# A change to a kernel

A Trainium2 kernel in raw Bass. Each change is traced through the code before it is run; then its result is given, and at the end why.

## The inputs

From the reference program:

~~~python
D_MODEL = 1024
BATCH = 1
SEQ = 256
DEPTH = 2
N_MIXERS = 2
N_A = (DEPTH + N_MIXERS - 1) // N_MIXERS
N_B = DEPTH // N_MIXERS
RWKV_HEAD = 64
RWKV_HEADS = D_MODEL // RWKV_HEAD
D_DECAY_LORA = max(32, int(round(1.8 * D_MODEL ** 0.5 / 32)) * 32)
D_AAA_LORA = max(32, int(round(1.8 * D_MODEL ** 0.5 / 32)) * 32)
D_MV_LORA = max(32, int(round(1.3 * D_MODEL ** 0.5 / 32)) * 32)
D_GATE_LORA = max(32, int(round(0.6 * D_MODEL ** 0.8 / 32)) * 32)
GN_EPS = RWKV_HEAD * 1e-5
ATT_HEADS = 16
ATT_HEAD_DIM = D_MODEL // ATT_HEADS
KV_LATENT = 128
IDX_HEADS = 8
IDX_DIM = 64
TOPK_MAX = 256
TOPK_DIV = 4
Q_BLOCK = 128
DSA_PROJ = ATT_HEADS * ATT_HEAD_DIM + KV_LATENT + IDX_HEADS * IDX_DIM + IDX_DIM + IDX_HEADS
REL_BUCKETS = 32
REL_MAX_DIST = 128
FFN_HIDDEN = -(-8 * D_MODEL // (3 * 256)) * 256
DEEPNORM_ALPHA = (2 * DEPTH) ** 0.25
DEEPNORM_BETA = (8 * DEPTH) ** -0.25
LN_EPS = 1e-5
DEPTH_2 = 4
N_MIXERS_2 = 3
N_FOX_LAYERS = (DEPTH_2 + 2) // 3
def setup_inputs(seed=0):
    out = dict(first_inputs(seed))
    for name, value in second_inputs(seed + 1).items():
        if name != "x":
            out[name + "_2"] = value
    return out
def setup_inputs(seed=0):
    import zlib
    import numpy as np
    out = dict(_drawn_inputs(seed))
    spreads = {}
    factors = {'rwkv_w1': 5.678,
     'rwkv_w2': 6.048,
     'rwkv_a1': 2.706,
     'rwkv_a2': 2.688,
     'rwkv_k_k': 5.525,
     'rwkv_k_a': 3.451,
     'rwkv_lnx_g': 4.338,
     'rwkv_lnx_b': 4.184,
     'dsa_kv_norm': 6.44,
     'fox_q_gain_2': 8.0,
     'fox_k_gain_2': 8.0,
     'gla_o_gain_2': 4.555,
     'gdn_o_gain_2': 5.702}
    for name, (base, spread) in spreads.items():
        noise = np.random.default_rng([zlib.crc32(name.encode()), seed]).standard_normal(out[name].shape)
        drawn = base * np.exp(spread * noise) if base else spread * noise
        out[name] = jnp.asarray(drawn.astype(out[name].dtype))
    for name, factor in factors.items():
        out[name] = (out[name] * factor).astype(out[name].dtype)
    return out
~~~

## The kernel

This version passes the check below. Parts that the changes do not touch are left out, as marked.

~~~python
from contextlib import ExitStack, contextmanager
import numpy as np
import concourse.bass as bass
from concourse import mybir
F32 = mybir.dt.float32
F32R = mybir.dt.float32r
U32 = mybir.dt.uint32
ALU = mybir.AluOpType
ACT = mybir.ActivationFunctionType
AX_X = mybir.AxisListType.X
P = 128
T = 256
NT = T // P
# ... lines 14 to 208 left out
        def sem(what):
            if what not in sems:
                sems[what] = nc.alloc_semaphore(f"{name}_{what}", num=self.numbers.pop(0))
            return sems[what]
# ... lines 213 to 221 left out
        self.eng, self.sem, self.n = eng, sem, 0
# ... lines 223 to 233 left out
class Ada:
    def __init__(self, core, at, items, sums, turn, turn_at=0):
        self.core, self.items = core, items
        self.sums = core.ps[:, sums, :]
        self.turned = core.ps[:, turn, turn_at:turn_at + 4 * len(items)]
        self.part = [core.place("ada_part", [P, COLS], at + 2048 * i) for i in range(min(2, len(items)))]
    def pe_sums(self, pe, sem, n):
# ... lines 241 to 244 left out
        for c in core.mod[l, b]:
            pe.wait_ge(core.wsem[c["slot"]], core.landed(c))
            for j in range(c["nk"]):
                k = c["k0"] + j
                r = core.nc.tensor.matmul(self.sums[32 * j:32 * j + 32, :], core.condz[:, k, :],
                                          core.raw[:, c["slot"], j, :], start=(k < KG), stop=(k >= KG))
            r.then_inc(core.direct, 1)
    def pe_turn(self, pe, sem, n):
        core = self.core
        pe.wait_ge(sem("ada_part"), n + 1)
        for j in range(COLS // P):
            r = core.nc.tensor.matmul(self.turned[:, 4 * n + j:4 * n + j + 1], self.part[n % 2][:, j * P:j * P + P],
                                      core.c("ones")[:, 0:1], start=True, stop=True)
        r.then_inc(sem("ada_turn"), 1)
    def act_part(self, act, sem, n):
# ... lines 260 to 264 left out
        core.nc.scalar.copy(self.part[n % 2][:, :], self.sums).then_inc(sem("ada_part"), 1)
    def dve_cols(self, dve, sem):
# ... lines 267 to 270 left out
        while n < len(self.items):
# ... lines 272 to 276 left out
            core.nc.vector.scalar_tensor_tensor(core.modc[:, l, nb * b:nb * b + w], self.turned[:, nb * n:nb * n + w], one(b),
# ... lines 278 to 430 left out
    def pe(self, pe, sem, between=None):
# ... lines 432 to 473 left out
class Norm:
# ... lines 475 to 478 left out
        st = core.place("nstat", [P, 64], at)
# ... lines 480 to 529 left out
    def squares(self, act, sem):
        for t in range(NT):
            act.wait_ge(self.xdone(sem), NT + t + 1)
            self.core.nc.scalar.activation(self.dump[:, t, :], self.core.x[:, t, :], ACT.Square, accum_out=self.ss[:, t:t + 1]).then_inc(self.s(sem, "ss"), 1)
# ... lines 534 to 582 left out
class LnRms(Norm):
    def __init__(self, core, tag, out, name, ln, scale, at, after):
        super().__init__(core, tag, out, name, at + 8192)
        self.ln, self.scale, self.after = ln, scale, after
# ... lines 587 to 603 left out
    def act(self, act, sem):
# ... lines 605 to 609 left out
        for t in range(NT):
            self.core.nc.scalar.activation(self.dump[:, t, :], self.core.x[:, t, :], ACT.Square, accum_out=self.ss[:, t:t + 1]).then_inc(self.s(sem, "ss"), 1)
# ... lines 612 to 639 left out
    def __init__(self, core, tag, out, name, ln, mod, at, after=None):
        super().__init__(core, tag, out, name, at + 16384)
        self.ln, self.mod, self.after = ln, mod, after
# ... lines 643 to 723 left out
class Rest:
    def __init__(self, core, norm, dst, side, scaled, silu=None):
        self.core, self.norm, self.dst, self.side, self.scaled, self.silu = core, norm, dst, side, scaled, silu
        self.split, self.job = norm.split, norm.job
# ... lines 728 to 730 left out
    def bank(self, n, t):
        return self.norm.out.bank(n, t)
    def pe(self, pe, sem):
        core, s, x = self.core, self.split, self.norm
# ... lines 735 to 741 left out
    def act(self, act, sem):
        self.norm.act(act, sem)
        if self.scaled:
            act.wait_ge(self.norm.s(sem, "rms"), 1)
        at = 0
        for n, blk in enumerate(self.job):
# ... lines 748 to 751 left out
            for t in range(NT):
                scale = self.norm.rs[:, t:t + 1] if self.scaled else 1.0
# ... lines 754 to 761 left out
    def dve(self, dve, sem):
        self.norm.dve(dve, sem)
# ... lines 764 to 766 left out
    def pool(self, pool, sem):
        self.norm.pool(pool, sem)
        self.run("pool", 0, pool, sem)
class Gated:
    def __init__(self, core, norm, gh, gl, at):
        self.core, self.norm, self.hi, self.lo = core, norm, gh, gl
        self.split, self.job, self.nb = norm.split, norm.job, len(norm.job)
        self.act_s = core.place("ffn_s", [P, 2, NT, T], at)
        self.h_s = core.place("ffn_h", [P, 2, NT, T], at + 4096)
    def bank(self, n, t):
        return self.core.ps[:, self.norm.out.bank(n, t), :]
# ... lines 778 to 786 left out
    def pe(self, pe, sem):
        core, s, x = self.core, self.split, self.norm
# ... lines 789 to 799 left out
    def act(self, act, sem):
# ... lines 801 to 804 left out
        self.norm.act(act, sem)
# ... lines 806 to 816 left out
    def dve(self, dve, sem):
# ... lines 818 to 822 left out
        self.norm.dve(dve, sem)
# ... lines 824 to 878 left out
    def pe(self, pe, sem, between=None):
# ... lines 880 to 898 left out
def stage_seam(core, before, name, scale, at, dst, side, silu=None, ahead=None):
# ... lines 900 to 934 left out
def stage_ffn(core, l, before, name, dst, side, scale=None, at=None, silu=None, ahead=None, bias=None):
# ... lines 936 to 945 left out
    if scale is None:
        norm = Ln(core, "n", back, name, (l, 1), (l + 1, SH1, SC1), lead, ln)
    else:
        norm = LnRms(core, "n", back, name, (l, 1), scale, at, ln)
    body = Rest(core, norm, dst, side, scale is not None, silu)
    with core.stage(f"{prev}_{name}") as (block, sem):
        @block.sync
        def _(sp):
# ... lines 954 to 957 left out
            norm.sync(sp, sem)
# ... lines 959 to 1096 left out
    kk, rows, st = w["kk"], w["rows"], w["st"]
# ... lines 1098 to 1202 left out
def stage_rwkv_prepare(core, m, w, items):
# ... lines 1204 to 1208 left out
    with core.stage("rwkv_prepare") as (block, sem):
# ... lines 1210 to 1213 left out
        def _(pe):
# ... lines 1215 to 1220 left out
            pe.wait_ge(sem("exps"), 2)
# ... lines 1222 to 1225 left out
            pe.wait_ge(sem("exps"), 3)
# ... lines 1227 to 1230 left out
        def _(act):
            act.wait_ge(sem("cum"), 2)
            for t in range(NT):
# ... lines 1234 to 1236 left out
                nc.scalar.activation(ep[:, t, :], c_in, ACT.Exp).then_inc(sem("exps"), 1)
                nc.scalar.activation(en[:, t, :], c_in, ACT.Exp, scale=-1.0).then_inc(sem("exps"), 1)
                nc.scalar.activation(ex[:, t, :], c_ex, ACT.Exp).then_inc(sem("exps"), 1)
# ... lines 1240 to 1248 left out
        def _(dve):
# ... lines 1250 to 1253 left out
            for t in range(NT):
                dve.wait_ge(sem("exps"), 3 * t + 3)
# ... lines 1256 to 1261 left out
class MidMemory:
    def __init__(self, core, m, w):
# ... lines 1264 to 1266 left out
        self.turned = core.place("turned", [P, 2 * NT, KD, 2, P], at)
# ... lines 1268 to 1280 left out
def stage_rwkv_mid(core, m, w, items):
    nc, ps = core.nc, core.ps
    mm = MidMemory(core, m, w)
    gram, turned, kgram, low, up, state = mm.gram, mm.turned, mm.kgram, mm.low, mm.up, mm.state
# ... lines 1285 to 1299 left out
    with core.stage("rwkv_mid") as (block, sem):
# ... lines 1301 to 1308 left out
        def _(pe):
# ... lines 1310 to 1318 left out
            def turn(u):
                t, p = units[u]
                if u >= 2:
                    pe.wait_ge(sem("turned"), u - 1)
# ... lines 1323 to 1325 left out
            def grams(u, i, done):
                t, p = units[u]
                for x in range(2):
                    ch = slice(64 * x, 64 * x + 64)
                    r = nc.tensor.matmul(ps[:, pair_bank(u) + x, i * T:i * T + T], turned[ch, 2 + t, p, i, :],
                                         turned[ch, 1 - t, p, :, :].rearrange("p a t -> p (a t)"), start=True, stop=True)
                r.then_inc(sem(done), 1)
            def b_grams(u):
                pe.wait_ge(sem("turned"), u + 1)
# ... lines 1335 to 1387 left out
            def rhs_state(q):
                r_ = rounds[q][1]
                pe.wait_ge(sem("state"), 2 * r_ + 2)
                for i in range(4):
                    r = nc.tensor.matmul(ps[:, r_, P * i:P * i + P], turned[:, 0, 4 * r_ + i, 0, :], state[:, 4 * r_ + i, :], start=True, stop=True)
# ... lines 1393 to 1400 left out
            def y(q):
                t, r_ = rounds[q]
                pe.wait_ge(sem("sa"), q + 1)
                for j in range(8):
                    if t and j % 2 == 0:
                        nc.tensor.matmul(ps[:, r_, 64 * j:64 * j + P], turned[:, 0, 4 * r_ + j // 2, 1, :], state[:, 4 * r_ + j // 2, :], start=True, stop=False)
# ... lines 1407 to 1476 left out
        def _(act):
# ... lines 1478 to 1505 left out
            for u, (t, p) in enumerate(units):
                act.wait_ge(sem("turn"), u + 1)
                nc.scalar.copy(turned[:, slots(t), p, :, :].rearrange("p i a t -> p i (a t)"),
                               ps[:, u % 2, :].rearrange("p (i t) -> p i t", i=2)).then_inc(sem("turned"), 1)
# ... lines 1510 to 1724 left out
class BiasTable:
# ... lines 1726 to 1737 left out
    def store(self, pool, sem):
        a, gpsimd = self.core.a, self.core.nc.gpsimd
        pool.wait_ge(sem("u"), 1)
        gpsimd.dma_start(a["bias_row"], self.u).then_inc(sem("row"), 16)
        pool.wait_ge(sem("row"), 16)
# ... lines 1743 to 1746 left out
def stage_dsa_prepare(core, w, items):
    nc, a, ps = core.nc, core.a, core.ps
    proj, st, ckv, kdup = w["proj"], w["st"], w["ckv"], w["kdup"]
# ... lines 1750 to 1752 left out
    with core.stage("dsa_prepare") as (block, sem):
# ... lines 1754 to 1780 left out
        def _(act):
            for t in range(NT):
                nc.scalar.activation(ckv[:, t, :], proj[:, t, c_kv:c_kv + LAT], ACT.Square, accum_out=st[:, t:t + 1]).then_inc(sem("ss"), 1)
# ... lines 1784 to 1883 left out
def stage_dsa_attend(core, w, items):
# ... lines 1885 to 1888 left out
    with core.stage("dsa_attend") as (block, sem):
# ... lines 1890 to 1945 left out
        def _(dve):
            def top(n):
# ... lines 1948 to 1953 left out
                for j in range(4):
                    nc.vector.tensor_tensor_reduce(out=lg[:, n % 2, j, 0:nk],
                                                   in0=ps[:, 2 * (n % 2) + j // 2, (j % 2) * T:(j % 2) * T + nk],
                                                   in1=bm[:, n % 2, j, 0:nk], scale=1.0, scalar=-3.0e38,
                                                   op0=ALU.add, op1=ALU.max, accum_out=mx[:, 4 * n + j:4 * n + j + 1]).then_inc(sem("max"), 1)
# ... lines 1959 to 1984 left out
        def _(act):
            def exps(n):
                t, g = units[n]
                nk = P * (t + 1)
                act.wait_ge(sem("nmax"), n + 1)
                for j in range(4):
                    nc.scalar.activation(lg[:, n % 2, j, 0:nk], lg[:, n % 2, j, 0:nk], ACT.Exp,
                                         bias=mx[:, 32 + 4 * n + j:33 + 4 * n + j],
                                         accum_out=sm[:, 4 * n + j:4 * n + j + 1]).then_inc(sem("exp"), 1)
            exps(0)
            for n in range(len(units)):
                if n + 1 < len(units):
                    exps(n + 1)
# ... lines 1998 to 2037 left out
def fox_sides(core, w, i):
    nc, a, ps = core.nc, core.a, core.ps
    st, sq, gains, fb, lf, tmp = w["st"], w["sq"], w["gains"], w["fb"], w["lf"], w["tmp"]
# ... lines 2041 to 2093 left out
    def squares(s):
        def fn(act, sem):
# ... lines 2096 to 2102 left out
            nc.scalar.activation(sq[:, :, :], qk[s], ACT.Square).then_inc(sem("sq"), 1)
        return fn
    def sums(s):
        def fn(dve, sem):
            dve.wait_ge(sem("sq"), s + 1)
            nc.vector.reduce_sum(st[:, 16 * s:16 * s + 16], by_head(sq), axis=AX_X).then_inc(sem("sums"), 1)
            dve.wait_ge(sem("sums"), s + 1)
# ... lines 2110 to 2125 left out
    def norm(s):
        def fn(dve, sem):
# ... lines 2128 to 2130 left out
            nc.vector.tensor_tensor(x, x, bc_in(rn, P), ALU.mult).then_inc(sem("norm"), 1)
        return fn
    def turn(s):
        def fn(pe, sem):
            pe.wait_ge(sem("norm"), s + 1)
# ... lines 2136 to 2145 left out
    def turned(s):
# ... lines 2147 to 2154 left out
    for s in range(2):
        side["act", 2 + 2 * s] = squares(s)
        side["dve", 3 + 2 * s] = sums(s)
        side["dve", 4 + 2 * s] = norm(s)
        side["pe", 5 + 2 * s] = turn(s)
        side["act", 5 + 2 * s] = turned(s)
    return side
class FoxMix(Mixer):
# ... lines 2163 to 2222 left out
    def act(self, act, sem, split):
# ... lines 2224 to 2226 left out
        for n, (t, g) in enumerate(self.units):
            act.wait_ge(sem("nmax"), n + 1)
            for j in range(4):
                nk = P * (t + 1)
                nc.scalar.activation(lg[:, n, j, 0:nk], lg[:, n, j, 0:nk], ACT.Exp, bias=mx[:, 16 + 4 * n + j:17 + 4 * n + j],
                                     accum_out=sm[:, 4 * n + j:4 * n + j + 1]).then_inc(sem("exp"), 1)
# ... lines 2233 to 2244 left out
    def dve(self, dve, sem, split):
        nc, w = self.core.nc, self.w
        lg, mx, sm, o = w["lg"], w["mx"], w["sm"], w["o"]
        def top(n):
            t, g = self.units[n]
            dve.wait_ge(sem("logits"), n + 1)
            for j in range(4):
                nc.vector.tensor_tensor_reduce(out=lg[:, n, j, 0:P * (t + 1)], in0=self.cell(n, j), in1=w[f"gate{t}"][:, 4 * g + j, :],
                                               scale=1.0, scalar=-3.0e38, op0=ALU.add, op1=ALU.max,
                                               accum_out=mx[:, 4 * n + j:4 * n + j + 1]).then_inc(sem("max"), 1)
# ... lines 2255 to 2282 left out
def fox(core, layer, i, before):
# ... lines 2284 to 2302 left out
    w["sq"] = core.place("sq", [P, NT, D], at)
# ... lines 2304 to 2312 left out
LH = 4
LV = 256
GLA_N = 3 * D + 16
def gla_sides(core, w, i):
# ... lines 2317 to 2377 left out
            nc.vector.scalar_tensor_tensor(la[:, t, :], ps[:, 5 + t, :], 0.0, tmp[:, t, :], ALU.min, ALU.subtract).then_inc(sem("la"), 1)
    @on("pe", 4)
    def _(pe, sem):
        for t in range(NT):
            pe.wait_ge(sem("la"), t + 1)
            nc.tensor.matmul(ps[:, (4, 7)[t], :], core.c("cum_in"), la[:, t, :], start=True, stop=True).then_inc(sem("cum"), 1)
        for h in range(LH):
            nc.tensor.matmul(ps[:, 5, h:h + 1], la[:, 0, h * P:h * P + P], core.c("half1"), start=True, stop=False)
            r = nc.tensor.matmul(ps[:, 5, h:h + 1], la[:, 1, h * P:h * P + P], core.c("half0"), start=False, stop=True)
        r.then_inc(sem("across"), 1)
    @on("act", 4)
    def _(act, sem):
        for t in range(NT):
            act.wait_ge(sem("cum"), t + 1)
            nc.scalar.activation(ep[:, t, :], ps[:, (4, 7)[t], :], ACT.Exp, scale=1.0 / 16).then_inc(sem("exps"), 1)
            nc.scalar.activation(en[:, t, :], ps[:, (4, 7)[t], :], ACT.Exp, scale=-1.0 / 16).then_inc(sem("exps"), 1)
        act.wait_ge(sem("across"), 1)
        nc.scalar.activation(w["across"][:, :], ps[:, 5, 0:LH], ACT.Exp, scale=1.0 / 16).then_inc(sem("across_e"), 1)
    @on("dve", 4)
    def _(dve, sem):
        dve.wait_ge(sem("taken"), 3 * NT)
        for t in range(NT):
            dve.wait_ge(sem("exps"), 2 * t + 2)
            nc.vector.scalar_tensor_tensor(q[:, t, :], q[:, t, :], float(P ** -0.5), ep[:, t, :], ALU.mult, ALU.mult).then_inc(sem("fold"), 1)
            nc.vector.tensor_tensor(k[:, t, :], k[:, t, :], en[:, t, :], ALU.mult).then_inc(sem("fold"), 1)
    @on("pe", 5)
    def _(pe, sem):
        pe.wait_ge(sem("fold"), 4)
        pe.wait_ge(sem("across_e"), 1)
        for b in range(LH):
            for j in range(2):
                for t in range(NT):
                    c = 2 * (b % 2) + j
                    r = nc.tensor.transpose(ps[:, 4 + b, j * T + t * P:j * T + t * P + P], (q, k)[b // 2][:, t, c * P:c * P + P], core.c("ident"))
            r.then_inc(sem("qk_turn"), 1)
    @on("act", 5)
    def _(act, sem):
        for b in range(LH):
            act.wait_ge(sem("qk_turn"), b + 1)
            nc.scalar.copy((qt, kt)[b // 2][:, 2 * (b % 2):2 * (b % 2) + 2, :], ps[:, 4 + b, :].rearrange("p (k t) -> p k t", t=T)).then_inc(sem("qk_out"), 1)
    return side
class GlaMix(Mixer):
    def __init__(self, core, w):
        self.core, self.w = core, w
        self.y = Tiles(core, w["o"], (0, 4))
    def values(self, pe, sem, t):
        w = self.w
        for h in range(LH):
            out = self.core.ps[:, 2 + 2 * t + h // 2, (h % 2) * LV:(h % 2) * LV + LV]
            r = self.core.nc.tensor.matmul(out, w["at"][:, t, h, :], w["v"][:, t, h * LV:h * LV + LV], start=True, stop=not t)
            if t:
                r = self.core.nc.tensor.matmul(out, w["qt"][:, h, t * P:t * P + P], w["state"][:, h, :], start=False, stop=True)
        r.then_inc(sem("o_mm"), 1)
    def pe(self, pe, sem, out):
        nc, ps, w = self.core.nc, self.core.ps, self.w
        for t in range(NT):
            tok = slice(t * P, t * P + P)
            for h in range(LH):
                r = nc.tensor.matmul(ps[:, t, h * P:h * P + P], w["kt"][:, h, tok], w["qt"][:, h, tok], start=True, stop=True)
            r.then_inc(sem("gram"), 1)
        for h in range(LH):
            r = nc.tensor.matmul(ps[:, 6 + h // 2, (h % 2) * LV:(h % 2) * LV + LV], w["k"][:, 0, h * P:h * P + P],
                                 w["v"][:, 0, h * LV:h * LV + LV], start=True, stop=True)
        r.then_inc(sem("state_mm"), 1)
        pe.wait_ge(sem("at"), 1)
        self.values(pe, sem, 0)
        pe.wait_ge(sem("at"), 2)
        pe.wait_ge(sem("state"), 2)
        self.values(pe, sem, 1)
        self.core.keep_warm(4, 6)
        pe.wait_ge(sem("oz"), 2)
        self.y.turn(pe, sem, 0)
        out.part(pe, sem, 0, 0)
        out.part(pe, sem, 1, 0)
        pe.wait_ge(sem("oz"), 4)
        self.y.turn(pe, sem, 1)
        out.part(pe, sem, 2, 0)
    def act(self, act, sem, split):
        nc, ps, w = self.core.nc, self.core.ps, self.w
        def squares(t):
            act.wait_ge(sem("o_mm"), t + 1)
            for h in range(LH):
                nc.scalar.activation(w["sq"][:, t, h, :], ps[:, 2 + 2 * t + h // 2, (h % 2) * LV:(h % 2) * LV + LV], ACT.Square,
                                     accum_out=w["st"][:, LH * t + h:LH * t + h + 1]).then_inc(sem("sq"), 1)
        split.act(act, 3)
        squares(0)
        squares(1)
        for t in range(NT):
            for h in range(2):
                self.y.high(act, sem, t, h)
    def dve(self, dve, sem, split):
        nc, ps, w = self.core.nc, self.core.ps, self.w
        st, z, o = w["st"], w["z"], w["o"]
        def mean(t):
            dve.wait_ge(sem("sq"), LH * (t + 1))
            nc.vector.tensor_scalar(st[:, 8 + LH * t:8 + LH * t + LH], st[:, LH * t:LH * t + LH], 1.0 / LV, RMS_EPS, ALU.mult, ALU.add).then_inc(sem("ms_o"), 1)
        def scaled(t):
            dve.wait_ge(sem("rstd_o"), t + 1)
            dve.wait_ge(sem("gz"), t + 1)
            for c in range(2):
                for h in (2 * c, 2 * c + 1):
                    cols = slice(h * LV, h * LV + LV)
                    r = nc.vector.scalar_tensor_tensor(o[:, t, cols], ps[:, 2 + 2 * t + c, (h % 2) * LV:(h % 2) * LV + LV],
                                                       st[:, 8 + LH * t + h:9 + LH * t + h], z[:, t, cols], ALU.mult, ALU.mult)
                r.then_inc(sem("oz"), 1)
        nc.vector.memset(w["at"][:, :, :, :], 0.0).then_inc(sem("zero"), 1)
        dve.wait_ge(sem("zero"), 1)
        for t in range(NT):
            dve.wait_ge(sem("gram"), t + 1)
            nc.vector.copy_predicated(w["at"][:, t, :, :], bc_out(self.core.c("tri"), LH).bitcast(U32),
                                      ps[:, t, :].rearrange("p (h t) -> p h t", t=P)).then_inc(sem("at"), 1)
        dve.wait_ge(sem("state_mm"), 1)
        for c in range(2):
            nc.vector.tensor_tensor(w["state"][:, 2 * c:2 * c + 2, :], ps[:, 6 + c, :].rearrange("p (h d) -> p h d", d=LV),
                                    bc_in(w["across"][:, 2 * c:2 * c + 2], LV), ALU.mult).then_inc(sem("state"), 1)
        for t in range(NT):
            x = z[:, t, :].rearrange("p (h j) -> p h j", j=LV)
            nc.vector.tensor_tensor(x, x, bc_out(w["rows"][:, :], LH), ALU.mult).then_inc(sem("gz"), 1)
        mean(0)
        split.dve(dve, 3)
        scaled(0)
        mean(1)
        self.y.low(dve, sem, 0, 0)
        self.y.low(dve, sem, 0, 1)
        scaled(1)
        self.y.low(dve, sem, 1, 0)
        self.y.low(dve, sem, 1, 1)
    def pool(self, pool, sem):
        st = self.w["st"]
        for t in range(NT):
            four = slice(8 + LH * t, 8 + LH * t + LH)
            pool.wait_ge(sem("ms_o"), t + 1)
            self.core.nc.gpsimd.tensor_tensor(st[:, four], st[:, four], self.core.c("mhalf")[:, 0:LH], ALU.pow).then_inc(sem("rstd_o"), 1)
def gla(core, layer, i, before):
    at = core.s0
    w = {}
    def put(name, shape):
        nonlocal at
        w[name] = core.place(name, shape, at)
        at += -(-int(np.prod(shape[1:])) * 4 // 32) * 32
    put("proj", [P, NT, GLA_N])
    put("o", [P, NT, D])
    proj, wide = w["proj"], in_width(GLA_N)
    c0 = 0
    for name, n in (("gl", 16), ("q", COLS), ("k", COLS), ("v", D), ("z", D)):
        w[name] = proj[:, :, c0:c0 + n]
        c0 += n
    def dst(b, t):
        return proj[:, t, b * wide:min(b * wide + wide, GLA_N)]
    for name, shape in (("glt", [33, T]), ("up", [33, COLS]), ("la", [P, NT, COLS]), ("tmp", [P, NT, COLS]), ("ep", [P, NT, COLS]),
                        ("en", [P, NT, COLS]), ("across", [P, LH]), ("qt", [P, LH, T]), ("kt", [P, LH, T])):
        put(name, shape)
    put("rows", [P, LV])
    part = at
    assert at + SOURCE_BYTES <= core.s1
    scale = core.cols[:, NORM_W + layer * KD:NORM_W + layer * KD + KD]
    stage_seam(core, before, f"gla_in{i}", scale, at, dst, gla_sides(core, w, i), 16 + 2 * COLS + D, f"gla_out{i}")
    at = part
    for name, shape in (("at", [P, NT, LH, P]), ("state", [P, LH, LV]), ("sq", [P, NT, LH, LV]), ("st", [P, 16])):
        put(name, shape)
    assert at <= core.s1
    return f"gla_out{i}", GlaMix(core, w)
QH = 4
VH = 8
CONV_N = 2 * QH * P + VH * P
GDN_N = CONV_N + VH * P + 2 * VH
CK = CONV_N // P
def gdn_sides(core, w, i):
    nc, ps = core.nc, core.ps
    u, ut, acc = w["u"], w["ut"], w["acc"]
    side = {}
    def turn(pe, sem, c):
        pe.wait_ge(sem("taken"), NT * (c + 2))
        if c:
            pe.wait_ge(sem("ut"), 2 * c)
        for b in range(2):
            for j in range(2):
                for t in range(NT):
# ... lines 2556 to 2558 left out
    def turned(act, sem, c):
# ... lines 2560 to 2609 left out
    def also(eng, n, fn):
        before = side.get((eng, n))
        def both(e, sem):
            if before is not None:
                before(e, sem)
            fn(e, sem)
        side[eng, n] = both
    for c in range(3):
        side["pe", c + 2] = step("pe", c, turn, (back,))
        side["act", c + 2] = step("act", c, turned, (silu, backed))
        if c < 2:
            side["dve", c + 2] = lambda dve, sem, c=c: conv(dve, sem, c)
    a, ab, st, g, sc, vec, sq = core.a, w["ab"], w["st"], w["g"], w["sc"], w["vec"], w["sq"]
    am, qk, rows = w["am"], w["qk"], w["row_bc"]
    small = lambda at: ps[:, 7, at:at + NT * VH].rearrange("p (i h) -> p i h", h=VH)
    by_head = lambda x: x.rearrange("p (h j) -> p h j", j=P)
    def vectors(sp, sem):
        sp.dma_start(vec[:, 0, :], a["gdn_a_log_2"][i:i + 1, :].broadcast_to([P, VH])).then_inc(sem("vec"), 16)
        sp.dma_start(vec[:, 1, :], a["gdn_dt_bias_2"][i:i + 1, :].broadcast_to([P, VH])).then_inc(sem("vec"), 16)
        sp.dma_start(w["rows"][:, :], a["gdn_o_gain_2"][i:i + 1, :].broadcast_to([P, P])).then_inc(sem("gain"), 16)
    def softplus(dve, sem):
        v = nc.vector
        dve.wait_ge(sem("vec"), 32)
        dve.wait_ge(sem("taken"), NT)
        v.tensor_tensor(sc[:, 0, :, :], ab[:, :, 0:VH], bc_out(vec[:, 1, :], NT), ALU.add).then_inc(sem("a"), 1)
        dve.wait_ge(sem("a"), 1)
        v.tensor_scalar(sc[:, 1, :, :], sc[:, 0, :, :], -1.0, None, ALU.mult).then_inc(sem("a"), 1)
        dve.wait_ge(sem("a"), 2)
        v.tensor_tensor(sc[:, 1, :, :], sc[:, 1, :, :], sc[:, 0, :, :], ALU.max).then_inc(sem("abs"), 1)
        v.tensor_scalar(sc[:, 2, :, :], sc[:, 0, :, :], 0.0, None, ALU.max).then_inc(sem("a"), 1)
    def logs(act, sem):
        act.wait_ge(sem("taken"), NT)
        nc.scalar.activation(w["beta"][:, :, :], ab[:, :, VH:2 * VH], ACT.Sigmoid).then_inc(sem("beta"), 1)
        act.wait_ge(sem("vec"), 32)
        act.wait_ge(sem("a"), 1)
        nc.scalar.activation(vec[:, 0, :], vec[:, 0, :], ACT.Exp).then_inc(sem("ea"), 1)
        act.wait_ge(sem("abs"), 1)
        nc.scalar.activation(sc[:, 1, :, :], sc[:, 1, :, :], ACT.Exp, scale=-1.0).then_inc(sem("e"), 1)
        act.wait_ge(sem("e"), 1)
        nc.scalar.activation(sc[:, 1, :, :], sc[:, 1, :, :], ACT.Ln, bias=core.c("ones")[:, 0:1]).then_inc(sem("e"), 1)
    def gate(dve, sem):
        v = nc.vector
        dve.wait_ge(sem("e"), 2)
        dve.wait_ge(sem("a"), 3)
        v.tensor_tensor(sc[:, 2, :, :], sc[:, 2, :, :], sc[:, 1, :, :], ALU.add).then_inc(sem("a"), 1)
        dve.wait_ge(sem("ea"), 1)
        dve.wait_ge(sem("a"), 4)
        v.scalar_tensor_tensor(g[:, :, :], sc[:, 2, :, :], -1.0, bc_out(vec[:, 0, :], NT), ALU.mult, ALU.mult).then_inc(sem("g"), 1)
        dve.wait_ge(sem("beta"), 1)
        v.tensor_scalar(w["nbeta"][:, :, :], w["beta"][:, :, :], -1.0, None, ALU.mult).then_inc(sem("nbeta"), 1)
    def cums(pe, sem):
        pe.wait_ge(sem("g"), 1)
        for t in range(NT):
            nc.tensor.matmul(ps[:, 7, 8 * t:8 * t + 8], core.c("tri"), g[:, t, :], start=True, stop=True)
            nc.tensor.matmul(ps[:, 7, 16 + 8 * t:24 + 8 * t], core.c("after"), g[:, t, :], start=True, stop=True)
            r = nc.tensor.matmul(ps[0:VH, 6, t * P:t * P + P], g[:, t, :], core.c("neg_tri"), start=True, stop=True)
        r.then_inc(sem("cums"), 1)
    def decays(act, sem):
        act.wait_ge(sem("cums"), 1)
        nc.scalar.copy(w["nrow"][0:VH, :], ps[0:VH, 6, 0:T]).then_inc(sem("nrow"), 1)
        nc.scalar.copy(w["gc"][:, :, :], small(0)).then_inc(sem("gc"), 1)
        nc.scalar.activation(w["ngc"][:, :, :], small(0), ACT.Copy, scale=-1.0).then_inc(sem("gc"), 1)
        nc.scalar.activation(w["egc"][:, :, :], small(0), ACT.Exp).then_inc(sem("gc"), 1)
        nc.scalar.activation(w["eaft"][:, :, :], small(16), ACT.Exp).then_inc(sem("gc"), 1)
    def cut(dve, sem):
        dve.wait_ge(sem("gc"), 3)
        dve.wait_ge(sem("nbeta"), 1)
        nc.vector.tensor_tensor(w["nbegc"][:, :, :], w["nbeta"][:, :, :], w["egc"][:, :, :], ALU.mult).then_inc(sem("nbegc"), 1)
    def spread(pool, sem):
        add = nc.gpsimd.tensor_tensor
        for k in range(VH):
            taps = core.cols[:, CONV + 2 * QH + k:CONV + 2 * QH + k + 3 * CK + 1:CK]
            add(w["diag"][:, k, :, :], bc_out(core.c("ident"), 4), bc_in(taps, P), ALU.mult).then_inc(sem("diag"), 1)
        pool.wait_ge(sem("nrow"), 1)
        nc.gpsimd.dma_start(a["gate_rows"], w["nrow"][0:VH, :]).then_inc(sem("row_out"), 16)
        pool.wait_ge(sem("row_out"), 16)
        src = bass.AP(tensor=a["gate_rows"].tensor, offset=0, ap=[[0, P], [T, VH], [1, T]])
        nc.gpsimd.dma_start(rows[:, :, :], src).then_inc(sem("row_in"), 16)
        pool.wait_ge(sem("row_in"), 16)
        for t in range(NT):
            add(am[:, VH * t:VH * t + VH, :], rows[:, :, t * P:t * P + P], bc_out(core.c("strict"), VH), ALU.add).then_inc(sem("row"), 1)
        for t in range(NT):
            add(qk[:, VH * t:VH * t + VH, :], rows[:, :, t * P:t * P + P], bc_out(core.c("incl_t"), VH), ALU.subtract).then_inc(sem("row"), 1)
        pool.wait_ge(sem("gain"), 16)
        pool.wait_ge(sem("qk_ms"), 1)
        add(st[:, 16:32], st[:, 16:32], core.c("mhalf")[:, 0:16], ALU.pow).then_inc(sem("rn"), 1)
        for t in range(NT):
# ... lines 2697 to 2707 stand in the diff
                    if turned:
                        r = nc.scalar.activation(qk[:, n, :], qk[:, n, :], ACT.Exp, scale=-1.0, bias=w["ngc"][:, t, h:h + 1])
                    else:
                        r = nc.scalar.activation(am[:, n, :], am[:, n, :], ACT.Exp, bias=w["gc"][:, t, h:h + 1])
                    r.then_inc(sem("dec_t" if turned else "dec"), 1)
        return fn
    def squares(act, sem):
        act.wait_ge(sem("back"), 4)
        for t in range(NT):
            nc.scalar.activation(sq[:, t, :], u[:, t, 0:2 * QH * P], ACT.Square).then_inc(sem("sq"), 1)
    def sums(dve, sem):
        dve.wait_ge(sem("sq"), 2)
        nc.vector.reduce_sum(st[:, 0:16], sq[:, :, :].rearrange("p i (h j) -> p (i h) j", j=P), axis=AX_X).then_inc(sem("sums"), 1)
        dve.wait_ge(sem("sums"), 1)
        nc.vector.tensor_scalar(st[:, 16:32], st[:, 0:16], RMS_EPS, None, ALU.add).then_inc(sem("qk_ms"), 1)
    def norm(dve, sem):
        dve.wait_ge(sem("rn"), 1)
        for t in range(NT):
            for s_ in range(2):
                x = by_head(u[:, t, s_ * QH * P:(s_ + 1) * QH * P])
                nc.vector.scalar_tensor_tensor(x, x, float(P ** -0.5) if s_ == 0 else 1.0,
                                               bc_in(st[:, 16 + 8 * t + 4 * s_:20 + 8 * t + 4 * s_], P), ALU.mult, ALU.mult).then_inc(sem("norm"), 1)
    side["sync", 0] = vectors
    side["pool", 0] = spread
    also("dve", 0, softplus)
    also("act", 0, logs)
    also("dve", 1, gate)
    before = side["pe", 2]
    side["pe", 2] = lambda pe, sem: (cums(pe, sem), before(pe, sem))
    first = side["act", 2]
# ... lines 2738 to 2747 stand in the diff
        def put(name, shape):
            nonlocal at
            t = core.place(name, shape, at)
            at += -(-int(np.prod(shape[1:])) * 4 // 32) * 32
            return t
        self.qkt = put("qkt", [P, 2 * QH, T])
        self.kdec = put("kdec", [P, VH, P])
        self.up = put("up", [P, NT * VH, P])
        self.ut = core.place("ut", [P, VH, T + 3], at)
        assert at + VH * (T + 3) * 4 <= core.s1 - 16384
        self.vn = [put("vn", [P, VH, P]) for _ in range(NT)]
        self.state = put("state", [P, VH, P])
        self.rhs = put("rhs", [P, VH, P])
        self.qs = put("qs", [P, VH, P])
        assert at <= core.s1
        at = core.s1
        self.low = put("low", [P, NT * VH, 96])
        self.x = [put("inv_x", [P, VH, 64]) for _ in range(2)]
        self.kq = put("kq", [P, NT, COLS])
        assert at <= core.hi_at
        at = core.lo_at
        self.wide = put("wide", [P, 16, 32])
        self.lt = put("lt", [P, 16, 16])
        self.inv = put("inv", [P, 16, 16])
        self.tmp = put("outer", [P, 64])
        assert at <= core.lo_at + 2 * 8192
        at = core.lo_at + 2 * 8192
        self.low4 = put("low4", [P, NT * VH, P])
        assert at <= core.s2
class GdnMix(Mixer):
    def __init__(self, core, w, at):
        self.core, self.w, self.mm = core, w, GdnMemory(core, at)
        self.y = Tiles(core, w["o"], (0, 4))
    def pe(self, pe, sem, out):
        core, nc, ps, w, mm = self.core, self.core.nc, self.core.ps, self.w, self.mm
        qkt, am, qk, up, low, u = mm.qkt, w["am"], w["qk"], mm.up, mm.low, w["u"]
        tok = lambda t: slice(t * P, t * P + P)
        odd = lambda ap: ap.rearrange("p (c two s) -> p c two s", two=2, s=32)[:, :, 1, :]
        def turn(s, t, bank):
            for h in range(QH):
                c0 = (s * QH + h) * P
                r = nc.tensor.transpose(ps[:, bank, h * P:h * P + P], u[:, t, c0:c0 + P], core.c("ident"))
            r.then_inc(sem("g_turn"), 1)
        def gram(t, bank, right, done):
            for h in range(QH):
                r = nc.tensor.matmul(ps[:, bank, h * P:h * P + P], qkt[:, QH + h, tok(t)], qkt[:, right + h, tok(t)], start=True, stop=True)
            r.then_inc(sem("g_" + done), 1)
        def value_turn(b):
            if b < 2:
                pe.wait_ge(sem("g_turned"), 4)
            else:
                pe.wait_ge(sem("g_ut"), b - 1)
            for j in range(2):
                for t in range(NT):
                    c0 = D + (2 * b + j) * P
                    r = nc.tensor.transpose(ps[:, b % 2, j * T + t * P:j * T + t * P + P], u[:, t, c0:c0 + P], core.c("ident"))
            r.then_inc(sem("g_v_turn"), 1)
        def value_conv(b):
            pe.wait_ge(sem("g_ut"), b + 1)
            if b >= 2:
                pe.wait_ge(sem("g_v"), b - 1)
            for t in range(NT):
                for j in range(2):
                    for tap in range(4):
                        r = nc.tensor.matmul(ps[:, 2 + b % 2, t * T + j * P:t * T + j * P + P], mm.ut[:, 2 * b + j, t * P + tap:t * P + tap + P],
                                             w["diag"][:, 2 * b + j, tap, :], start=t == 0 and j == 0 and tap == 0, stop=t == 1 and j == 1 and tap == 3)
            r.then_inc(sem("g_conv"), 1)
        def each(q, out, lhs, right, done):
            for h in range(VH):
                r = nc.tensor.matmul(out(h), lhs(VH * q + h, h), right(VH * q + h, h), start=True, stop=True)
            r.then_inc(sem("g_" + done), 1)
        def split(b, h, n=P):
            return ps[0:n, b, 64 * h:64 * h + 64].rearrange("p (c s) -> p c s", s=32)
        def wide(bank):
            return lambda h: ps[:, bank + h // 4, (h % 4) * P:(h % 4) * P + P]
        def turn_up(q, n):
            if q == 0 and n:
                pe.wait_ge(sem("g_low4"), 2)
            elif q:
                pe.wait_ge(sem("g_low" if n else "g_low4"), 1)
# ... lines 2828 to 2943 left out
    def act(self, act, sem, split):
# ... lines 2945 to 2994 left out
        def squares(t):
            for c in range(2):
                act.wait_ge(sem("g_o" if t else "g_o_mm"), c + 1)
                src = w["o"][:, 1, half(c)] if t else ps[:, 4 + c, :]
                nc.scalar.activation(w["sq"][:, t, half(c)], src, ACT.Square).then_inc(sem("g_sq"), 1)
# ... lines 3000 to 3022 left out
    def dve(self, dve, sem, split):
# ... lines 3024 to 3028 left out
        am, up, low, z, o, st = w["am"], mm.up, mm.low, w["z"], w["o"], w["st"]
# ... lines 3030 to 3081 left out
        def root(t):
            dve.wait_ge(sem("g_sq"), 2 * t + 2)
            v.reduce_sum(st[:, 8 * t:8 * t + 8], heads(w["sq"][:, t, :]), axis=AX_X).then_inc(sem("g_total"), 1)
# ... lines 3085 to 3132 left out
        qk, up, u, z, st = w["qk"], mm.up, w["u"], w["z"], w["st"]
# ... lines 3134 to 3154 left out
def gdn(core, layer, i, before):
# ... lines 3156 to 3184 left out
    w["row_bc"], w["sq"] = core.place("row_bc", [P, VH, T], at), core.place("sq", [P, NT, D], at + 8192)
    stage_seam(core, before, f"gdn_in{i}", scale, at, dst, gdn_sides(core, w, i))
    w["sq"] = w["am"].rearrange("p (i h) j -> p i (h j)", i=NT)
# ... lines 3188 to 3227 left out
        before = rwkv(core, first, later)
        before = dsa(core, last, before)
# ... lines 3230 to 3257 left out
~~~

## The check

Each version is built for the chip and then run in the instruction-level simulator with its race detector on. The run must end, and the outputs must be finite and agree with the reference within bounds. A version can fail by a data race, a semaphore race, a deadlock, NaN or inf, wrong values, a read of memory that it has not written, or a refusal by the build. The simulator fills memory that was never written with NaN and refuses most reads of bytes that still belong to an earlier tile.

## Change 1, to the kernel above

~~~diff
--- before.py
+++ after.py
@@ -2697,11 +2697,9 @@
             pool.wait_ge(sem("dec"), VH * t + VH)
             x = am[:, VH * t:VH * t + VH, :]
             add(x, x, bc_in(w["nbeta"][:, t, :], P), ALU.mult).then_inc(sem("decay"), 1)
-    def exps(turned):
+    def exps(turned, tiles):
         def fn(act, sem):
-            if not turned:
-                act.wait_ge(sem("row"), 2)
-            for t in range(NT):
+            for t in tiles:
                 act.wait_ge(sem("row"), 2 * turned + t + 1)
                 for h in range(VH):
                     n = VH * t + h
@@ -2738,10 +2736,11 @@
     side["act", 2] = lambda act, sem: (decays(act, sem), first(act, sem))
     also("dve", 3, cut)
     also("act", 4, squares)
-    also("act", 4, exps(False))
-    also("dve", 5, sums)
-    also("act", 5, exps(True))
-    also("dve", 6, norm)
+    also("act", 4, exps(False, (0,)))
+    also("dve", 4, sums)
+    also("act", 5, exps(False, (1,)))
+    also("act", 5, exps(True, (0, 1)))
+    also("dve", 5, norm)
     return side
 class GdnMemory:
     def __init__(self, core, at):
~~~

### Trace

1. The diff, hunk by hunk.
   - `exps(turned)` becomes `exps(turned, tiles)`. The early `if not turned: act.wait_ge(sem("row"), 2)` goes, and the loop runs over `tiles`. It touches `am`, `qk`, `gc`, `ngc` and the semaphores `row`, `dec`, `dec_t`.
   - `exps(False)` in act slot 4 becomes `exps(False, (0,))`.
   - `sums` moves from dve slot 5 to dve slot 4 (`sq`, `st[:, 0:32]`, `sums`, `qk_ms`).
   - `exps(False, (1,))` is added to act slot 5, ahead of `exps(True, (0, 1))`.
   - `norm` moves from dve slot 6 to dve slot 5 (`u` columns 0:1024, `st[:, 16:32]`, `rn`, `norm`).

2. Values of `row`. Pool issues four adds, each with `.then_inc(sem("row"), 1)`: `am[:, 0:8, :]` brings 1, `am[:, 8:16, :]` brings 2, `qk[:, 0:8, :]` brings 3 and `qk[:, 8:16, :]` brings 4. The new waits are `2 * turned + t + 1`: 1 for (False, 0), 2 for (False, 1), 3 for (True, 0), 4 for (True, 1). Each names the add that wrote the half about to be read.

3. Does dropping the wait for 2 let ScalarE meet Pool's second add? After `row` reaches 1, ScalarE rewrites `am[:, n, :]` for n = 0 to 7, in place. Pool may still be writing `am[:, 8:16, :]`. Slots of 128 floats do not overlap: bytes 0 to 4095 of `am` against 4096 to 8191. Pool's next adds read `rows` and write `qk`, neither of which the first exponentials touch. The accesses are disjoint.

4. Can a different increment satisfy `row >= 1`? Only Pool increments `row`, and the printed Pool code issues the am-0 add first. The Trainium skill calls the GpSimd queue strict FIFO, and says an instruction completes when all eight cores report done. It also warns that a core may run ahead into the next instruction. That warning concerns stale reads across cores. Here the completion increment of add 0 is what is waited on, and add 1 cannot complete on all cores before add 0 has. The count 1 therefore means am-0.

5. `dec` counts. Slot 4 gives 8 increments (n = 0 to 7), slot 5 gives 8 more (n = 8 to 15), total 16. Pool waits `VH * t + VH`, which is 8 and then 16. At 8 it multiplies `am[:, 0:8, :]` by `nbeta`, while ScalarE may be at n = 8 to 15: disjoint slots again. The total is the old one. `dec_t` still gets 16 from slot 5, in the old order t = 0, 1.

6. Does the bias `w["gc"][:, t, h:h + 1]` lose an ordering? `gc` is written by ScalarE in `decays`, in slot 2. The old wait for `row` 2 passed through Pool, whose waits in `spread` ahead of both am adds are `nrow`, `row_out` and `row_in`; there is none between add 0 and add 1. So 2 carried nothing about `gc` that 1 does not. Between the write and the read lie slot 3, the slot 4 work, and `squares` with `act.wait_ge(sem("back"), 4)`, all still there. The second half's read comes later than before. Nothing is lost.

7. Can `sums` in dve slot 4 block for ever? It waits `sq` 2, from `squares` in act slot 4, which waits `back` 4. The producers of `back` involve the convolution chunks; the printed DVE part, `conv` for c = 0 and 1, sits in dve slots 2 and 3, ahead of `sums`. `cut` in dve slot 3 needs `gc` 3 from act slot 2. No printed act code up to slot 4 waits on anything issued by DVE after slot 3: `logs` waits `a` and `abs` from dve slot 0, and `decays` waits `cums`, fed by `g` from dve slot 1. The runner lines that step through the slots are left out. The GLA sides do place a DVE wait on `exps` in slot 4 against an act slot 4 producer, so a same-slot dependence of DVE on ScalarE is within what that runner allows.

8. Can `norm` in dve slot 5 block for ever? It waits `rn` 1. Pool raises `rn` after `gain` 16 and `qk_ms` 1, and only afterwards waits `dec` 8 and 16. `gain` is a DMA from the sync slot. `qk_ms` comes from `sums`, now earlier on DVE. So `rn` never depends on act slot 5. Pool's earlier waits in `spread` need `nrow` from act slot 2 and its own DMAs. The order runs act 4 squares, dve 4 sums, Pool power, dve 5 norm, without returning to itself.

9. And the split exponentials? `exps(False, (0,))` needs only Pool's first add. `exps(False, (1,))` in slot 5 needs the second. Pool reaches all four row adds without waiting for `dec`, `qk_ms` or `gain`, which come later in its stream. Its wait for `dec` 16 merely lasts until act slot 5. No cycle.

10. Does `norm`, run sooner, overwrite `u` while somebody reads it? It rewrites columns 0:1024 of `u`. `squares` reads them: its increments bring `sq` 2, then `sums`, `qk_ms`, `rn`, then `norm`, so the read is finished. The forward turns of those chunks precede convolution and `back` 4. The block writes for `c = 1` are covered by `pe.wait_ge(sem("taken"), NT * (c + 2))`, 6, before chunk 1 is turned; later blocks fill later columns. The value columns from `D` on are untouched by `norm`. The order held by semaphores is unchanged.

11. Scratch and small operands. `sums` reads `sq`, which begins 8192 bytes after `row_bc`; `row_bc` is 8 * 256 * 4 = 8192 bytes, so they abut and do not overlap. The renaming of `w["sq"]` onto `am` follows the `stage_seam` call and `gdn_sides` took the old tile. `nbeta`, read by Pool in the decay multiply, is still ordered: `cut` waits `nbeta` 1 on DVE before `sums`, and Pool passes `qk_ms` 1 first. `st[:, 16:32]` goes from DVE to Pool through `qk_ms`, and back through `rn`.

12. Registration. `also("dve", 4, sums)` finds no printed earlier function there (`conv` fills 2 and 3), which `also` handles through `before is not None`. Dve slot 5 then holds `norm`; fox also uses dve slots 4 and 5. Act slot 5 gets the am half and then the qk halves through nested `both` calls. All 32 exponentials are issued exactly once, so the values are unchanged.

13. Weighing. The riskiest new access is ScalarE's in-place exponential over `am[:, 0:8, :]` while Pool writes `am[:, 8:16, :]`; the wait `2 * turned + t + 1` = 1 and the disjoint slots close it. The second risk is a DVE stall in slot 4, which the printed producers close; the unseen runner leaves a small remainder. The forecast is a pass.

Verdict before the run: it passes the check (chance of passing: 88 in 100).

### Result

The version read memory that it had not written, or went out of bounds.

~~~text
RuntimeError: Attempt to read data for sbuf tensor sq_193_9471 (id: 205) accessed memory that's potentially conflicting with
  - squares_199_9477 (line 105, 
~~~

## Trying a fix

The message says a read of `sq_193` met bytes still held by `squares_199`; line 105 belongs to the latter, and the rest is cut. The tile `sq` is read by `sums`, moved from dve slot 5 to 4. Its guard is `dve.wait_ge(sem("sq"), 2)`. `GlaMix.act` also raises `sem("sq")`, LH * NT = 8 times. `sem` keys by name, and `gla` hands its mixer on as `before`, so gdn's seam stage likely runs both: the count stands at 8 before `squares` starts, and 2 guards nothing. Work between the DVE slots likely hid this, and `squares_199` is likely the norm's dump. The repair can be a count that only `squares` raises. A private name does that, whatever mixer precedes; waiting for 10 would tie it to gla. No other printed name is shared by those two.

~~~diff
--- before.py
+++ after.py
@@ -2713,7 +2713,7 @@
         act.wait_ge(sem("back"), 4)
         for t in range(NT):
-            nc.scalar.activation(sq[:, t, :], u[:, t, 0:2 * QH * P], ACT.Square).then_inc(sem("sq"), 1)
+            nc.scalar.activation(sq[:, t, :], u[:, t, 0:2 * QH * P], ACT.Square).then_inc(sem("qk_sq"), 1)
     def sums(dve, sem):
-        dve.wait_ge(sem("sq"), 2)
+        dve.wait_ge(sem("qk_sq"), 2)
         nc.vector.reduce_sum(st[:, 0:16], sq[:, :, :].rearrange("p i (h j) -> p (i h) j", j=P), axis=AX_X).then_inc(sem("sums"), 1)
         dve.wait_ge(sem("sums"), 1)
~~~

`qk_sq` starts at zero and only the two Square activations raise it, so `sums` cannot read `sq` before both have written. `GlaMix` keeps its counts of 4 and 8. The stage takes one more semaphore from `numbers`, whose length is not printed. DVE now truly waits in slot 4 for act slot 4; its printed producers need DVE only up to slot 3, but a left-out evacuation order could close a cycle. A pass is likely. Chance of passing: 80 in 100.

The patched version passed the check.

The run bears out that a name raised only by gdn's `squares` closes the fault, and that the stage had a semaphore to spare; the patched version was not run on a chip. The patch cures the fault and gives up no part of the change, at the cost of one more semaphore. That both layers' code shares the stage, what tile `squares_199` is, and what hid the fault in slot 5 remain readings of left-out lines. The printed lines show no other place to mend.

## Why change 1 failed

The deciding rule comes from the kernel's own `sem(what)`: `if what not in sems` makes one semaphore per name and stage, and a wait for at least a count does not ask who raised it. The refusal of a stale read is the checker's. The passing kernel has the same shared name and the same wait for 2, so the later placement in slot 5 protected it, likely through runner lines not printed. On a chip that wait would not order the read after the write, and stale sums could reach `norm`.

The trace in hindsight. Step 7 went wrong first: "It waits `sq` 2, from `squares` in act slot 4". It assumed a sole producer and tested only for a deadlock. Step 10 built on it: "its increments bring `sq` 2" and "so the read is finished". Neither follows once GLA's increments count, and its close, "The order held by semaphores is unchanged", is false for the write and the read of `sq`. Steps 8 and 13 inherit the assumption.

Step 11 checked that `sq` abuts `row_bc`, but not whether `sq` was written before `sums`.

The printed code had the evidence. `mean` waits `LH * (t + 1)` on the same name, and `GdnMix` prefixes its own with `g_`, as in `sem("g_sq")`, a hint that mixer and side names meet in one stage. Step 4 asked for foreign increments of `row`; no step asked it of `sq`.

To carry over. For a wait for at least a count, list every increment of the name in all the code that may share its stage. An increment that the wait does not count is safe if it is ordered after the wait, or after the increments that the wait counts; otherwise it may meet the threshold in their place. Ask this again when a consumer moves earlier, since its old position may have been what ordered it.
